# A change to a kernel

A Trainium2 kernel in raw Bass. Each change is traced through the code before it is run; then its result is given, and at the end why.

## The inputs

From the reference program:

~~~python
D_MODEL = 1024
BATCH = 1
SEQ = 512
DEPTH = 2
GROUP_WIDTH = D_MODEL // 4
N_GROUP_HEADS = 4
HEAD_DIM = GROUP_WIDTH // N_GROUP_HEADS
SC_KERNEL = 3
CF_KERNEL = 31
FFN_KERNEL = 3
MOBA_BLOCK = 256
MOBA_TOPK = 3
QUERY_BLOCK = 128
ROPE_THETA = 500000.0
ROPE_DIM = HEAD_DIM // 4
MLA_Q_RANK = 3 * GROUP_WIDTH // 2
MLA_KV_RANK = GROUP_WIDTH // 2
MLA_NOPE_DIM = HEAD_DIM
MLA_ROPE_DIM = HEAD_DIM // 2
MLA_V_DIM = HEAD_DIM
D_FF = ((8 * D_MODEL // 3 + 127) // 128) * 128
EPS = 1e-6
NEG = -1e30
SC_COLS = 3 * GROUP_WIDTH
CF_COLS = 2 * GROUP_WIDTH
MOBA_COLS = 3 * GROUP_WIDTH
MLA_COLS = MLA_Q_RANK + MLA_KV_RANK + MLA_ROPE_DIM
IN_COLS = SC_COLS + CF_COLS + MOBA_COLS + MLA_COLS
SPLITS = (SC_COLS, SC_COLS + CF_COLS, SC_COLS + CF_COLS + MOBA_COLS)
MIX_WIDTH = 4 * GROUP_WIDTH
kernel_name = "hybrid_parallel_conv_moba_mla_block"
_drawn_inputs = setup_inputs
def setup_inputs(seed: int = 0) -> dict:
    key = jax.random.key(seed)
    ks = jax.random.split(key, 20)
    f32 = jnp.float32
    def nrm(k, shape, scale):
        return jax.random.normal(k, shape, f32) * scale
    def gain(k, shape):
        return 1.0 + 0.02 * jax.random.normal(k, shape, f32)
    L = DEPTH
    return {
        "x": jax.random.normal(ks[0], (BATCH, SEQ, D_MODEL), f32),
        "norm_mix_pre": gain(ks[1], (L, D_MODEL)),
        "norm_mix_post": gain(ks[2], (L, D_MODEL)),
        "norm_ffn_pre": gain(ks[3], (L, D_MODEL)),
        "norm_ffn_post": gain(ks[4], (L, D_MODEL)),
        "w_in": nrm(ks[5], (L, D_MODEL, IN_COLS), D_MODEL ** -0.5),
        "conv_a": nrm(ks[6], (L, SC_KERNEL, GROUP_WIDTH), SC_KERNEL ** -0.5),
        "conv_b": nrm(ks[7], (L, CF_KERNEL, GROUP_WIDTH), CF_KERNEL ** -0.5),
        "conv_b_bias": nrm(ks[8], (L, GROUP_WIDTH), 0.01),
        "ln_b_gain": gain(ks[9], (L, GROUP_WIDTH)),
        "ln_b_bias": nrm(ks[10], (L, GROUP_WIDTH), 0.01),
        "mla_q_norm": gain(ks[11], (L, MLA_Q_RANK)),
        "mla_kv_norm": gain(ks[12], (L, MLA_KV_RANK)),
        "w_uq": nrm(ks[13], (L, MLA_Q_RANK, N_GROUP_HEADS * (MLA_NOPE_DIM + MLA_ROPE_DIM)), MLA_Q_RANK ** -0.5),
        "w_ukv": nrm(ks[14], (L, MLA_KV_RANK, N_GROUP_HEADS * (MLA_NOPE_DIM + MLA_V_DIM)), MLA_KV_RANK ** -0.5),
        "w_out": nrm(ks[15], (L, MIX_WIDTH, D_MODEL), MIX_WIDTH ** -0.5),
        "w_ffn_up": nrm(ks[16], (L, D_MODEL, 2 * D_FF), D_MODEL ** -0.5),
        "conv_ffn": nrm(ks[17], (L, FFN_KERNEL, 2 * D_FF), FFN_KERNEL ** -0.5),
        "w_ffn_down": nrm(ks[18], (L, D_FF, D_MODEL), D_FF ** -0.5),
    }
def setup_inputs(seed=0):
    import zlib
    import numpy as np
    out = dict(_drawn_inputs(seed))
    spreads = {}
    factors = {'norm_ffn_post': 3.274,
     'conv_b_bias': 4.33,
     'ln_b_gain': 10.462,
     'ln_b_bias': 35.045,
     'mla_q_norm': 8.0,
     'mla_kv_norm': 8.0}
    for name, (base, spread) in spreads.items():
        noise = np.random.default_rng([zlib.crc32(name.encode()), seed]).standard_normal(out[name].shape)
        drawn = base * np.exp(spread * noise) if base else spread * noise
        out[name] = __import__('jax').numpy.asarray(drawn.astype(out[name].dtype))
    for name, factor in factors.items():
        out[name] = (out[name] * factor).astype(out[name].dtype)
    return out
~~~

## The kernel

This version passes the check below. Parts that the changes do not touch are left out, as marked.

~~~python
import concourse.bass as bass
from concourse import mybir
from contextlib import ExitStack
P = 128
T = 512
TC = T // P
D = 1024
KD = D // P
HALF = D // 2
DEPTH = 2
GW = 256
HEADS = 4
DH = 64
MLA_ROPE = 32
MLA_QK = DH + MLA_ROPE
Q_RANK, KV_RANK = 384, 128
D_FF = 2816
NF = D_FF // P
EPS = 1e-6
MASKED = -1e30
MOBA_SCALE = DH ** -0.5
MLA_SCALE = MLA_QK ** -0.5
# ... lines 23 to 48 left out
U_UKV, U_UR, U_UQ = 21, 22, 23
U_OUT = 24
U_UP = U_OUT + 2 * KD
U_DOWN = U_UP + 2 * NF
NU = U_DOWN + 2 * NF
RAW, SPLIT = 3, 4
LEAD = 3
# ... lines 56 to 71 stand in the diff
    if g in LATE_BANKS:
# ... lines 73 to 82 stand in the diff
def bank_user(g, bank):
    if bank == CF_BANK:
# ... lines 85 to 95 left out
    return sum(SQUARES[e] for e in EVENTS[:EVENTS.index(ev)])
# ... lines 97 to 99 left out
def rms_no(l, stage, what, c):
# ... lines 101 to 103 left out
        return TC + l * 16 + 8 + c
    return TC + l * 16 + stage * 8 + RMS_ORDER.index((what, c))
# ... lines 106 to 116 stand in the diff
    bf16 = mybir.dt.bfloat16
    ALU = mybir.AluOpType
    ACT = mybir.ActivationFunctionType
    def fp(ap):
        return ap.bitcast(f32)
    with ExitStack() as ctx:
        def sem(name):
            return ctx.enter_context(nc.semaphore(name))
        at = [-(-nc.sbuf_base // 32) * 32]
        def place(name, shape, dt, offset=None, width=4):
            size = width
            for n in shape[1:]:
                size *= n
            if offset is None:
                offset = at[0]
                at[0] += -(-size // 32) * 32
            return nc.alloc_sbuf_tensor_at(name, shape, dt, offset=offset)
        x = place("x", [P, TC, D], f32)
        xn = place("xn", [P, KD, 2, T], f32r)
        slots_at = at[0]
        hid = place("hid", [P, NF, 2, T], f32r)
        SLOT = 2 * T * 4
        raw = place("raw", [P, RAW, 8 * P], f32)
# ... lines 140 to 146 stand in the diff
        var = place("var", [P, TC], f32)
        rstd = place("rstd", [P, TC], f32)
        ln_var = place("ln_var", [P, TC], f32)
        ln_rstd = place("ln_rstd", [P, TC], f32)
        power = place("power", [P, TC], f32)
# ... lines 152 to 165 stand in the diff
        th = place("th", [P, T], f32, tmp_at + 4096)
        yt = place("yt", [P, 2, HALF], f32, tmp_at)
# ... lines 168 to 170 left out
        Y_SLOT = dict(a=0, b=2, c=4, d=6)
        QM, KM, VM, VL, CQN, CKVN, PT = 8, 10, 12, 14, 16, 19, 16
        def slot(n):
# ... lines 174 to 186 stand in the diff
        shuf = place("shuf", [P, T], f32, slot(Y_SLOT["d"] + 1))
        kr_tok = place("kr_tok", [P, TC, MLA_QK], f32, slot(21))
        cf_th = place("cf_th", [P, 2, T], f32, slot(Y_SLOT["c"]))
        kr = place("kr", [P, 2, T], f32r, slot(Y_SLOT["c"] + 1))
        ml_rot = place("ml_rot", [P, T], f32, slot(Y_SLOT["d"]))
        ml_shuf = place("ml_shuf", [P, T], f32, slot(Y_SLOT["d"]) + 4 * T)
        ln_sq = place("ln_sq", [P, 2, T], f32, slot(Y_SLOT["d"] + 1))
# ... lines 194 to 199 stand in the diff
        ml_k = [xn[:, HEADS + h, :, :] for h in range(HEADS)]
        ps = ctx.enter_context(nc.psum_tensor("ps", [P, 8, T], f32))
# ... lines 202 to 208 left out
        rope_in = sem("rope_in")
        raw_in = [sem(f"raw_in{s}") for s in range(RAW)]
# ... lines 211 to 216 stand in the diff
        rms_var = sem("rms_var")
# ... lines 218 to 224 left out
        group_done = sem("group_done")
# ... lines 226 to 249 left out
        y_ready = sem("y_ready")
# ... lines 251 to 253 left out
        rot_hi = sem("rot_hi")
        qk_ready = sem("qk_ready")
# ... lines 256 to 266 left out
        kr_hi = sem("kr_hi")
        kr_lo = sem("kr_lo")
        kr_placed = sem("kr_placed")
        keys_moved = sem("keys_moved")
        queries_moved = sem("queries_moved")
        rope_ready = sem("rope_ready")
        rope_placed = sem("rope_placed")
        qn_hi = sem("qn_hi")
        qn_ready = sem("qn_ready")
        kn_hi = sem("kn_hi")
        kn_ready = sem("kn_ready")
        q_taken = sem("q_taken")
        score_done = sem("score_done")
        masked = sem("masked")
        exp_done = sem("exp_done")
        inv_done = sem("inv_done")
        prob_done = sem("prob_done")
# ... lines 284 to 290 stand in the diff
        tanh_done = sem("tanh_done")
# ... lines 292 to 325 left out
        ROWS = 2 * (KD - 1) + 2 * (NF - 1)
        def released(l, u):
# ... lines 328 to 334 stand in the diff
                    return y_done, l * 2 * TC + 2 * half + 2
                return row_done, l * ROWS + half * (KD - 1) + k + 1
# ... lines 337 to 345 left out
        def split_hi(act, l, u):
            l, u = l + u // NU, u % NU
            if l == DEPTH:
                return
            nk, n = unit_shape(u)
            r, turn = (l * NU + u) % RAW, (l * NU + u) // RAW
            act.wait_ge(raw_in[r], 16 * (turn + 1))
            if l * NU + u >= SPLIT:
                s, count = released(*divmod(l * NU + u - SPLIT, NU))
                act.wait_ge(s, count)
            act.activation(wsp[:, u % SPLIT, 0, 0:nk * n], raw[:, r, 0:nk * n], ACT.Copy).then_inc(hi_done, 1)
        def split_lo(eng, l, u):
            l, u = l + u // NU, u % NU
            if l == DEPTH:
                return
            nk, n = unit_shape(u)
            eng.wait_ge(hi_done, l * NU + u + 1)
            eng.tensor_tensor(wsp[:, u % SPLIT, 1, 0:nk * n], raw[:, (l * NU + u) % RAW, 0:nk * n],
                              fp(wsp[:, u % SPLIT, 0, 0:nk * n]), ALU.subtract).then_inc(lo_done, 1)
# ... lines 365 to 378 left out
        def _(sp):
# ... lines 380 to 417 left out
            for table, tile in zip(rope_tables, (rope_c, rope_d)):
                sp.dma_start(tile[:, :, :], table.rearrange("s p t -> p s t")).then_inc(rope_in, 16)
            for l in range(DEPTH):
                for u in range(NU):
                    if l == 0 and u < RAW:
                        continue
                    load(l, u)
# ... lines 425 to 431 stand in the diff
                        sp.wait_ge(row_done, l * ROWS + 2 * (KD - 1) + NF - 1 + 2)
# ... lines 433 to 436 left out
            for c in range(TC):
                sp.wait_ge(x_done, (2 * DEPTH - 1) * TC + c + 1)
# ... lines 439 to 441 left out
        def _(pe):
            def product(dst, a, b, start, stop):
                pe.matmul(dst, a[0], b[0], start=start, stop=False, skip_group_check=True)
                pe.matmul(dst, a[0], b[1], start=False, stop=False, skip_group_check=True)
                return pe.matmul(dst, a[1], b[0], start=False, stop=stop, skip_group_check=True)
# ... lines 447 to 458 left out
            def bank_free(l, g):
                if g < G_QK:
                    s, count = (cf_tanh if g % 2 == 0 else glu_done), l * 2 + g // 2 + 1
                elif g < G_V:
                    s, count = qk_taken, l * 4 + g - G_QK + 1
                elif g < G_CKV:
                    s, count = vm_ready, l * 2 + g - G_V + 1
                elif g == G_CKV:
                    s, count = lat_in, l * 4 + 1
                elif g == G_KR:
                    s, count = kr_taken, l + 1
                elif g < G_SC:
                    s, count = lat_in, l * 4 + G_CQ.index(g) + 2
                elif g < G_MK:
                    c, kind = divmod(g - G_SC, 3)
                    s, count = (sc_gate, sc_prod, sc_val)[kind], l * 2 + c + 1
                elif g < G_MV:
                    s, count = kn_ready, l * 2 + g - G_MK + 1
                elif g < G_MR:
# ... lines 478 to 487 stand in the diff
            def bank_taken_over(l, g, bank=None):
                user = bank_user(g, bank_of(g) if bank is None else bank)
# ... lines 490 to 498 left out
            def first_groups(l, n, stage, u0, g0):
                for half in range(2):
                    cols = slice(half * 2 * P, (half + 1) * 2 * P)
                    pe.wait_ge(xl_done, n * 2 * TC + 4 * half + 4)
                    for j in range(4):
                        weights_ready(l, u0 + j)
                        last = dense(u0 + j, bank_of(g0 + j), [(a[:, cols], b[:, cols]) for a, b in x_pairs], cols=cols)
                        if half:
                            last.then_inc(group_done, 1)
# ... lines 508 to 511 left out
            def row_product(l, u, k, nk, stage, half):
# ... lines 513 to 519 stand in the diff
                                       k == 0, k == nk - 1)
                    if k == nk - 1:
                        last.then_inc(y_done, 1)
                if k < nk - 1:
                    last.then_inc(row_done, 1)
# ... lines 525 to 555 left out
            for l in range(DEPTH):
# ... lines 557 to 620 left out
                dense(U_UR, bank_of(G_MR), latents).then_inc(group_done, 1)
                weights_ready(l, U_UQ)
                for i in range(2):
                    g = G_MQ + i
# ... lines 625 to 705 stand in the diff
                for j in range(4, 2 * NF):
                    weights_ready(l, U_UP + j)
                    bank_free(l, G_UP + j - 4)
                    dense(U_UP + j, bank_of(G_UP + j), x_pairs).then_inc(group_done, 1)
# ... lines 710 to 719 left out
        def _(pool):
            pool.memset(ident[:, :], 0.0).then_inc(ident_set, 1)
            pool.memset(causal[:, :], 0.0).then_inc(ident_set, 1)
            pool.memset(ones[:, :], 1.0).then_inc(ident_set, 1)
# ... lines 724 to 730 stand in the diff
            def sums(ev, l):
# ... lines 732 to 746 left out
            for l in range(DEPTH):
# ... lines 748 to 759 left out
                pool.wait_ge(q_taken, l + 1)
# ... lines 761 to 779 stand in the diff
                            token_rsqrt(rms_no(l, stage, what, c))
        @block.vector
        def _(dve):
# ... lines 783 to 792 left out
            def group_ready(g, l):
                dve.wait_ge(group_done, l * NG + g + 1)
# ... lines 795 to 861 left out
            for l in range(DEPTH):
# ... lines 863 to 865 left out
                def rotate(e, shuf_, table, half, rows_, g, taken, count):
                    mask = [(j + half) % (2 * half) if j < 2 * half else j for j in range(32)]
                    src = ps[rows_, bank_of(g), :]
                    dve.tensor_tensor(e, src, table[rows_, 0, :], ALU.mult)
                    dve.stream_shuffle(shuf_, src, mask).then_inc(taken, 1)
# ... lines 871 to 873 left out
                    return dve.tensor_tensor(e, e, shuf_, ALU.add)
# ... lines 875 to 881 stand in the diff
                    dve.tensor_tensor(dst[:, 1, :], sc_w[:, :], fp(dst[:, 0, :]), ALU.subtract).then_inc(y_ready, 1)
                cf_j = 0
                for g in range(G_MK):
# ... lines 885 to 888 left out
                    if G_V < g <= G_V + 2:
                        i = g - 1 - G_V
                        dve.wait_ge(vm_hi, l * 2 + i + 1)
                        dve.tensor_tensor(vm[:, 1, 2 * i:2 * i + 2, :], val_at(i, 0, GW),
# ... lines 893 to 900 stand in the diff
                        scale_ready("ckv", l)
                        dve.tensor_tensor(lat[:, 3, :], lat[:, 3, :], ps[:, STAT, :], ALU.mult).then_inc(lat_norm, 1)
                    if g == 18:
                        dve.wait_ge(lat_hi, l * 4 + 1)
                        dst = hid[:, CKVN]
# ... lines 906 to 984 left out
                    for _ in range(CF_VECTOR.get(g, 0)):
# ... lines 986 to 995 left out
                        else:
                            st.wait()
                            dve.scalar_tensor_tensor(cf_out[:, 0, :], cf_u[:, 0, j:j + T], col(l, "conv_b", 2 * j),
                                                     ps[:, CF_BANK, :], ALU.mult, ALU.add).then_inc(cf_conv, 1)
                own(sc_val, l * 2 + 2)
# ... lines 1001 to 1008 stand in the diff
                    dve.tensor_tensor(vl[:, 1, 2 * half:2 * half + 2, :],
                                      ps[:, bank_of(G_MV + half), :].rearrange("p (c d) -> p c d", c=2),
                                      fp(vl[:, 0, 2 * half:2 * half + 2, :]), ALU.subtract).then_inc(vl_ready, 1)
# ... lines 1012 to 1015 left out
                for i in range(2):
# ... lines 1017 to 1054 stand in the diff
                dve.wait_ge(gain_in, 16 + l * 64 + 32)
                for n in range(KD):
# ... lines 1057 to 1153 left out
        def _(act):
# ... lines 1155 to 1186 left out
            def group_ready(g, l):
                act.wait_ge(group_done, l * NG + g + 1)
# ... lines 1189 to 1199 left out
            split_hi(act, 0, 2)
# ... lines 1201 to 1206 stand in the diff
                    act.wait_ge(rot_done, l * 5 + n + 1)
                    if n < 4:
# ... lines 1209 to 1215 stand in the diff
                def latent(j, g):
                    group_ready(g, l)
                    act.activation(lat[:, j, :], ps[:, bank_of(g), :], ACT.Copy).then_inc(lat_in, 1)
                cf_j = 0
                for g in range(G_MK):
# ... lines 1221 to 1234 left out
                    for _ in range(CF_SCALAR.get(g, 0)):
                        j, cf_j = cf_j, cf_j + 1
                        if j == 0:
                            act.wait_ge(glu_done, l * 2 + 2)
                            act.activation(cf_out[:, 1, :], cf_u[:, 1, 0:T], ACT.Identity, scale=col(l, "conv_b", 1),
                                           bias=col(l, "conv_b_bias", 1)).then_inc(cf_prod, 1)
# ... lines 1241 to 1243 left out
                        act.activation(cf_tmp[:, j % 2, :], cf_u[:, 1, j:j + T], ACT.Copy,
# ... lines 1245 to 1251 stand in the diff
                        latent(G_CQ.index(g - 1), g - 1)
# ... lines 1253 to 1285 left out
                    if g >= G_SC and (g - G_SC) % 3 == 0:
                        c = (g - G_SC) // 3
                        if c:
                            act.wait_ge(y_ready, l * 4 + 1)
                        group_ready(g, l)
                        act.activation(sc_w[:, :], ps[:, bank_of(g), :], ACT.Copy).then_inc(sc_gate, 1)
# ... lines 1292 to 1298 stand in the diff
                    act.activation(vl[:, 0, 2 * half:2 * half + 2, :],
                                   ps[:, bank_of(G_MV + half), :].rearrange("p (c d) -> p c d", c=2),
                                   ACT.Copy).then_inc(vl_hi, 1)
# ... lines 1302 to 1335 stand in the diff
                for n in range(KD):
# ... lines 1337 to 1404 left out
    half = dim // 2
# ... lines 1406 to 1440 left out
~~~

## The check

Each version is built for the chip and then run in the instruction-level simulator with its race detector on. The run must end, and the outputs must be finite and agree with the reference within bounds. A version can fail by a data race, a semaphore race, a deadlock, NaN or inf, wrong values, a read of memory that it has not written, or a refusal by the build. The simulator fills memory that was never written with NaN and refuses most reads of bytes that still belong to an earlier tile. The race detector takes semaphore waits and drains, with what follows from them, as order. Queue order serves between TensorE's matmuls and transposes, except in the row-tile case below; on another engine it does not order a compute instruction's write after an earlier compute instruction's read, whatever the distance. It also counts as data races, when nothing orders them, two engines on one PSUM bank and 32-partition quadrant, reads included; two matmuls from different row tiles of one tiling mode into one bank and quadrant; and two Pool instructions in which different Q7 cores both read or both write the same 16 partitions, the cores being counted from each operand's start partition. A wait on an engine's compute instruction covers its earlier compute instructions. Most reads of SBUF or PSUM bytes last written under another tensor's name are refused, padding included.

## Change 1, to the kernel above

~~~diff
--- before.py
+++ after.py
@@ -56,16 +56,16 @@
 assert NU % SPLIT == 0
 G_CF, G_QK, G_V, G_CKV, G_KR, G_SC = 0, 4, 8, 10, 12, 15
 G_CQ = (11, 13, 14)
-G_MK, G_MV, G_MR, G_MQ, G_PV = 21, 23, 25, 26, 28
-G_UP = 36
+G_MK, G_MV, G_MR, G_MQ = 21, 23, 25, 26
+G_UP = 28
 NG = G_UP + 2 * NF
-STAT, SCORE0, PT_BANKS = 4, 5, (2, 3)
+STAT, SCORE_BANKS, PT_BANKS = 4, (5, 6, 7, 4), (2, 3)
 RING = (0, 1, 2, 3, 5, 6)
 CF_BANK = 7
 VAL_BANKS = (2, 3, STAT, 5)
 LATE_BANKS = {G_CKV: 6, G_CQ[0]: 0, G_KR: 3}
 LATENT_BANKS = (5, 3, 6, 7, 0, 1, 2)
-PV_BANKS = (0, 1, 7)
+PV_BANKS = (0, 1)
 UP_BANKS = (4, 5, 6, 7)
 MIX, FFN = 0, 1
 def bank_of(g):
@@ -73,10 +73,8 @@
         return LATE_BANKS[g]
     if g < G_MK:
         return RING[g % len(RING)]
-    if g < G_PV:
+    if g < G_UP:
         return LATENT_BANKS[g - G_MK]
-    if g < G_UP:
-        return PV_BANKS[(g - G_PV) % 3]
     return UP_BANKS[(g - G_UP) % 4]
 def banks_of(g):
     return VAL_BANKS[2 * (g - G_V):2 * (g - G_V) + 2] if g in (G_V, G_V + 1) else (bank_of(g),)
@@ -106,11 +104,28 @@
 CF_VECTOR = {3: 2, 4: 1, 5: 1, 6: 1, 7: 1, 8: 4, 9: 4, 10: 4, 11: 2, 12: 4, 13: 4, 14: 3}
 CF_SCALAR = {3: 1, **{g: 3 for g in range(4, 14)}}
 assert sum(CF_VECTOR.values()) == CF_TAPS and sum(CF_SCALAR.values()) == CF_TAPS
-N_ATT = 2 * HEADS * TC
-NPROB = 3
+PARTS = ((0, 1), (2,), (3,))
+NP = len(PARTS)
+N_HEAD = 2 * HEADS
+N_UNIT = N_HEAD * NP
+N_ROW = N_HEAD * TC
+NPROB = 5
+WARM_UNITS = N_UNIT // 2
 TRAIL = 3
-VALUES_AFTER = (3, 5, 6)
+VALUES_AT, PV_TAKEN = (4, 5), 6
 ATT_TAIL = TRAIL + 5
+OUT_HI, OUT_LO = (8, 11, 14), (9, 10, 12, 13, 15, 16)
+OUT_EARLY = {N_UNIT + 1: 0, N_UNIT + 2: 1}
+PT_POS = (0, 3, 1, 2)
+def unit(t):
+    return divmod(t, NP)
+def head_of(turn):
+    return turn ^ 1
+def chunks_of(t):
+    h, part = unit(t)
+    return [(slice((c == 1) * P, ((c == 1) + c + 1) * P), h * TC + c) for c in PARTS[part]]
+def blocks_of(t):
+    return sum(c + 1 for c in PARTS[unit(t)[1]])
 def hybrid_trunk_kernel(nc, inp, rope_tables, out):
     f32 = mybir.dt.float32
     f32r = mybir.dt.float32r
@@ -140,7 +155,8 @@
         wsp = place("wsp", [P, SPLIT, 2, 8 * P], f32r)
         ident = place("ident", [P, P], f32)
         ones = place("ones", [P, P], f32)
-        causal = place("causal", [P, T], f32)
+        ident_r = place("ident_r", [P, P], f32r)
+        causal_r = place("causal_r", [P, P], f32r)
         rope_c = place("rope_c", [P, 2, T], f32)
         rope_d = place("rope_d", [P, 2, T], f32)
         vec_all = place("vec_all", [P, DEPTH, NVEC], f32)
@@ -152,14 +168,13 @@
         ssq = place("ssq", [P, 16], f32)
         rms_v = place("rms_v", [P, 16], f32)
         rms_r = place("rms_r", [P, 16], f32)
-        negmax = place("negmax", [P, N_ATT], f32)
-        rowsum = place("rowsum", [P, N_ATT], f32)
-        rowinv = place("rowinv", [P, N_ATT], f32)
+        negmax = place("negmax", [P, N_ROW], f32)
+        rowsum = place("rowsum", [P, N_ROW], f32)
+        rowinv = place("rowinv", [P, N_ROW], f32)
         tmp_at = at[0]
         cf_out = place("cf_out", [P, 2, T], f32, tmp_at)
         sc_u = place("sc_u", [P, T + 2], f32, tmp_at + 4096)
         sq = place("sq", [P, 2, T], f32, tmp_at + 10240)
-        sm = place("sm", [P, 2, T], f32, tmp_at + 10240)
         prob = place("prob", [P, NPROB, T], f32, tmp_at + 4096)
         c_g = place("c_g", [P, T], f32, tmp_at)
         c_v = place("c_v", [P, T], f32, tmp_at + 2048)
@@ -174,13 +189,10 @@
             return slots_at + n * SLOT
         vm = hid[:, VM:VM + 2, :, :].rearrange("p a b t -> p (a b t)").rearrange("p (s c d) -> p s c d", s=2, c=TC)
         vl = hid[:, VL:VL + 2, :, :].rearrange("p a b t -> p (a b t)").rearrange("p (s c d) -> p s c d", s=2, c=TC)
-        pt_early = hid[:, PT:PT + 2, :, :].rearrange("p a b t -> p (a b t)")\
-            .rearrange("p (n s k t) -> p n s k t", n=2, s=2, k=2)
-        pt_late = hid[:, PT + 2:PT + 6, :, :].rearrange("p a b t -> p (a b t)")\
-            .rearrange("p (n s k t) -> p n s k t", n=2, s=2, k=4)
-        def pt_of(h, c, s):
-            tile = pt_early if c < 2 else pt_late
-            return tile[:, h % 2, s, 0:c + 1, (c % 2) * P:(c % 2 + 1) * P]
+        pt = hid[:, PT:PT + 6, :, :].rearrange("p a b t -> p (a b t)").rearrange("p (n s k t) -> p n s k t", n=2, s=2, k=12)
+        def pt_of(t, s):
+            h, part = unit(t)
+            return pt[:, h % 2, s, part:part + NP * blocks_of(t) - NP + 1:NP, :]
         cf_u = place("cf_u", [P, 2, T + CF_TAPS - 1], f32, slot(VL))
         sc_w = place("sc_w", [P, T], f32, slot(VL) + 5120)
         rot = place("rot", [P, 2, T], f32, slot(Y_SLOT["d"]))
@@ -194,6 +206,7 @@
         ml_rope = place("ml_rope", [P, 2, T], f32r, slot(Y_SLOT["d"] + 1))
         cf_tmp = place("cf_tmp", [P, 2, T], f32, slot(CQN + 2))
         lat = place("lat", [P, 4, T], f32, slot(20))
+        causal = place("causal", [P, P], f32, slot(PT))
         rows = place("rows", [P, DEPTH, 2, P], f32, slot(4))
         gains = [place("gain_mix", [P, 2, D], f32, slot(QM)), place("gain_ffn", [P, 2, D], f32, slot(0))]
         ml_q = [xn[:, h, :, :] for h in range(HEADS)]
@@ -211,6 +224,7 @@
         ident_set = sem("ident_set")
         hi_done = sem("hi_done")
         lo_done = sem("lo_done")
+        lo_half = sem("lo_half")
         vt_done = sem("vt_done")
         vec_set = sem("vec_set")
         ssq_done = sem("ssq_done")
@@ -284,7 +298,9 @@
         pt_done = sem("pt_done")
         pt_hi = sem("pt_hi")
         pt_ready = sem("pt_ready")
+        pv_done = sem("pv_done")
         pv_hi = sem("pv_hi")
+        mask_set = sem("mask_set")
         pv_ready = sem("pv_ready")
         tap_done = sem("tap_done")
         taps_done = sem("taps_done")
@@ -328,7 +344,7 @@
             if u < U_UKV:
                 return group_done, l * NG + (G_CKV if U_VAL <= u < U_CKV else u if u in (U_CKV, U_CQ) else u + 1)
             if u < U_OUT:
-                return group_done, l * NG + (G_MR, G_MQ, G_PV)[u - U_UKV]
+                return group_done, l * NG + (G_MR, G_MQ, G_UP)[u - U_UKV]
             if u < U_UP:
                 half, k = divmod(u - U_OUT, KD)
                 if k == KD - 1:
@@ -425,7 +441,7 @@
                     if u == U_OUT + RAW - 1:
                         place_heads(l)
                     if u == U_OUT + 4:
-                        sp.wait_ge(score_done, l * N_ATT + N_ATT // 2)
+                        sp.wait_ge(score_done, l * N_UNIT + N_UNIT // 2)
                         load_gain(MIX, 0, "norm_mix_post", l)
                         load_gain(MIX, 1, "norm_ffn_pre", l)
                     if u == U_DOWN + NF + 5:
@@ -478,10 +494,8 @@
                     s, count = vl_ready, l * 2 + g - G_MV + 1
                 elif g == G_MR:
                     s, count = q_taken, l + 1
-                elif g < G_PV:
+                elif g < G_UP:
                     s, count = qn_ready, l * 2 + g - G_MQ + 1
-                elif g < G_UP:
-                    s, count = pv_ready, l * 2 * HEADS + g - G_PV + 1
                 else:
                     s, count = taps_done, l * 2 * NF + g - G_UP + 1
                 pe.wait_ge(s, count)
@@ -513,7 +527,8 @@
                 weights_ready(l, u)
                 w = weights(u)
                 for c in (2 * half, 2 * half + 1):
-                    t = slice(c * P, (c + 1) * P)
+                    at_ = PT_POS[c] if stage == MIX and k >= KD // 2 else c
+                    t = slice(at_ * P, (at_ + 1) * P)
                     for f in range(2):
                         last = product(ps[:, y_bank(stage, c) + f, :], (hid[:, k, 0, t], hid[:, k, 1, t]),
                                        (w[:, 0, 0, f * HALF:(f + 1) * HALF], w[:, 1, 0, f * HALF:(f + 1) * HALF]),
@@ -625,81 +640,100 @@
                     bank_taken_over(l, g)
                     dense(U_UQ, bank_of(g), latents, c0=i * P).then_inc(group_done, 1)
                 def scores(t):
-                    h, c = divmod(t, TC)
-                    if t < 2:
-                        bank_free(l, (G_MK, G_MV)[t])
+                    turn, part = unit(t)
+                    h = head_of(turn)
+                    bank = SCORE_BANKS[t % 4]
+                    if t < 3:
+                        bank_free(l, (G_MK, G_MV, G_MV + 1)[t])
+                    elif t > 3:
+                        pe.wait_ge(exp_done, l * N_UNIT + t - 3)
+                    if h < HEADS:
+                        r = slice(DH * (h % 2), DH * (h % 2) + DH)
+                        q, k = hid[:, QM + h // 2], hid[:, KM + h // 2]
                     else:
-                        pe.wait_ge(masked, l * N_ATT + t - 1)
-                    if h < HEADS:
-                        r0 = DH * (h % 2)
-                        q, k = hid[:, QM + h // 2], hid[:, KM + h // 2]
-                        r = slice(r0, r0 + DH)
-                    else:
-                        if c == 0:
-                            if t == N_ATT // 2:
-                                pe.wait_ge(keys_moved, (l + 1) * 32)
-                                pe.wait_ge(queries_moved, (l + 1) * 32)
-                                pe.wait_ge(kr_placed, (l + 1) * 64)
-                                pe.wait_ge(rope_placed, (l + 1) * 64)
+                        if t == N_UNIT // 2:
+                            pe.wait_ge(keys_moved, (l + 1) * 32)
+                            pe.wait_ge(queries_moved, (l + 1) * 32)
+                            pe.wait_ge(kr_placed, (l + 1) * 64)
+                            pe.wait_ge(rope_placed, (l + 1) * 64)
                         q, k = ml_q[h - HEADS], ml_k[h - HEADS]
                         r = slice(0, MLA_QK)
-                    n = (c + 1) * P
-                    product(ps[:, SCORE0 + t % 2, 0:n], (q[r, 0, c * P:n], q[r, 1, c * P:n]),
-                            (k[r, 0, 0:n], k[r, 1, 0:n]), True, True).then_inc(score_done, 1)
+                    if part == 0:
+                        pe.matmul(ps[:, bank, :].rearrange("p (c k) -> p c k", c=2)[:, :, 0:P], ident_r[:, :],
+                                  causal_r[:, :].unsqueeze(1).broadcast_to([P, 2, P]), start=True, stop=False,
+                                  skip_group_check=True)
+                    else:
+                        pe.matmul(ps[:, bank, (part + 1) * P:(part + 2) * P], ident_r[:, :], causal_r[:, :],
+                                  start=True, stop=False, skip_group_check=True)
+                    for c, (cols, _) in zip(PARTS[part], chunks_of(t)):
+                        last = product(ps[:, bank, cols], (q[r, 0, c * P:(c + 1) * P], q[r, 1, c * P:(c + 1) * P]),
+                                       (k[r, 0, 0:(c + 1) * P], k[r, 1, 0:(c + 1) * P]), False, True)
+                    last.then_inc(score_done, 1)
+                def keep_clock(bank):
+                    pe.matmul(ps[:, bank, :], ident_r[:, :], vm[:, 0, 0:2, :].rearrange("p c d -> p (c d)"),
+                              start=True, stop=True, skip_group_check=True)
                 def transposes(t):
-                    c = t % TC
-                    pe.wait_ge(prob_done, l * N_ATT + t + 1)
+                    bank = PT_BANKS[t % 2]
                     if t >= 2:
-                        pe.wait_ge(pt_ready, l * N_ATT + t - 1)
-                    else:
-                        bank_free(l, (G_MQ + 1, G_MK + 1)[t])
-                    for kc in range(c + 1):
-                        last = pe.transpose(ps[:, PT_BANKS[t % 2], kc * P:(kc + 1) * P],
-                                            prob[:, t % NPROB, kc * P:(kc + 1) * P], ident[:, :])
+                        pe.wait_ge(pt_ready, l * N_UNIT + t - 1)
+                    elif t == 0:
+                        bank_free(l, G_MQ + 1)
+                    if t < WARM_UNITS:
+                        keep_clock(bank)
+                    pe.wait_ge(prob_done, l * N_UNIT + t + 1)
+                    for b in range(blocks_of(t)):
+                        last = pe.transpose(ps[:, bank, b * P:(b + 1) * P], prob[:, t % NPROB, b * P:(b + 1) * P],
+                                            ident[:, :])
                     last.then_inc(pt_done, 1)
-                def values(h, part):
-                    g = G_PV + h
-                    late = part > 0
-                    if part < 2:
-                        pe.wait_ge(pt_ready, l * N_ATT + TC * h + (TC if late else 2))
+                def values(turn, part):
+                    h, bank = head_of(turn), PV_BANKS[turn // 2 % 2]
                     if part == 0:
-                        bank_free(l, g - 3 if h >= 3 else (G_MR, G_MQ, G_MV + 1)[h])
+                        pe.wait_ge(pt_ready, l * N_UNIT + NP * (turn + 1))
+                        if turn in (0, 2):
+                            bank_free(l, (G_MR, G_MQ)[turn // 2])
+                        elif turn % 2 == 0:
+                            pe.wait_ge(pv_ready, l * HEADS + turn // 2 - 1)
                     v = vm if h < HEADS else vl
-                    c0 = (h % HEADS) // 2 * P
-                    tile, q0, kcs = (pt_late, 2, (0, 1) if part == 1 else (2, 3)) if late else (pt_early, 0, (0, 1))
-                    for kc in kcs:
-                        skip = max(kc - q0, 0) * P
-                        last = product(ps[:, bank_of(g), q0 * P + skip:(q0 + 2) * P],
-                                       [v[:, s, kc, c0:c0 + P] for s in range(2)],
-                                       [tile[:, h % 2, s, kc, skip:2 * P] for s in range(2)],
-                                       kc == 0, kc == q0 + 1)
-                    if part == 2:
-                        last.then_inc(group_done, 1)
-                def keep_clock():
-                    pe.matmul(ps[:, STAT, :], hid[:, QM, 0, 0:P], hid[:, KM, 0, :], start=True, stop=True,
-                              skip_group_check=True)
+                    c0, m = h % HEADS // 2 * P, P if h % 2 else DH
+                    for kc in (2 * part, 2 * part + 1):
+                        first, end = ((0, 4), (1, 4), (1, 3), (2, 3))[kc]
+                        probs = [pt[:, turn % 2, s, NP * kc + first:NP * kc + end, :].rearrange("p k t -> p (k t)")
+                                 for s in range(2)]
+                        last = product(ps[0:m, bank, first * P:end * P], [v[:, s, kc, c0:c0 + m] for s in range(2)], probs,
+                                       kc == 0, kc == 3)
+                    if part:
+                        last.then_inc(pv_done, 1)
+                def out_row(half, k):
+                    if half == 0 and k == 0:
+                        pe.wait_ge(y_ready, l * 4 + 4)
+                        pe.wait_ge(exp_done, (l + 1) * N_UNIT)
+                    if half == 0 and k >= KD // 2:
+                        pe.wait_ge(pv_ready, l * HEADS + k - KD // 2 + 1)
+                    if half == 1 and k == 0:
+                        pe.wait_ge(pt_ready, (l + 1) * N_UNIT)
+                    row_product(l, U_OUT + half * KD + k, k, KD, MIX, half)
                 pe.wait_ge(qk_ready, l * 4 + 4)
-                for t in range(N_ATT + ATT_TAIL):
-                    if t < N_ATT:
+                if l == 0:
+                    pe.wait_ge(mask_set, 2)
+                for t in range(N_UNIT + ATT_TAIL):
+                    if t < N_UNIT:
                         scores(t)
-                    for _ in range(2 if t < TRAIL else 1 if t < N_ATT // 2 else 0):
-                        keep_clock()
-                    if TRAIL <= t < N_ATT + TRAIL:
+                    if t < TRAIL:
+                        if t == 0:
+                            bank_free(l, G_MK + 1)
+                        for _ in range(2):
+                            keep_clock(PT_BANKS[1])
+                    for h in range(N_HEAD):
+                        if t - TRAIL - NP * h in VALUES_AT:
+                            values(h, VALUES_AT.index(t - TRAIL - NP * h))
+                    if TRAIL <= t < N_UNIT + TRAIL:
                         transposes(t - TRAIL)
-                    for part, after in enumerate(VALUES_AFTER):
-                        h, r = divmod(t - TRAIL - after, TC)
-                        if r == 0 and 0 <= h < 2 * HEADS:
-                            values(h, part)
-                pe.wait_ge(y_ready, l * 4 + 4)
-                pe.wait_ge(masked, (l + 1) * N_ATT)
-                bank_free(l, G_PV + 6)
+                    if t in OUT_EARLY:
+                        out_row(0, OUT_EARLY[t])
                 for half in range(2):
                     for k in range(KD):
-                        if half == 0 and k == KD - 1:
-                            bank_free(l, G_PV + 7)
-                        if half == 1 and k == 0:
-                            pe.wait_ge(pt_ready, (l + 1) * N_ATT)
-                        row_product(l, U_OUT + half * KD + k, k, KD, MIX, half)
+                        if half or k >= len(OUT_EARLY):
+                            out_row(half, k)
                         if half == 1 and k in (4, 6):
                             transposes_x(2 * l + 1, MIX, (k - 4) // 2)
                 first_groups(l, 2 * l + 1, MIX, U_UP, G_UP)
@@ -724,7 +758,7 @@
             pool.wait_ge(ident_set, 3)
             pool.affine_select(out=ident[:, :], in_=ident[:, :], compare_op=ALU.not_equal, fill=1.0, base=0,
                                pattern=[[-1, P]], channel_multiplier=1).then_inc(ident_set, 1)
-            pool.affine_select(out=causal[:, T - P:T], in_=causal[:, T - P:T], compare_op=ALU.is_ge, fill=MASKED,
+            pool.affine_select(out=causal[:, :], in_=causal[:, :], compare_op=ALU.is_ge, fill=MASKED,
                                base=0, pattern=[[-1, P]], channel_multiplier=1).then_inc(ident_set, 1)
             pool.memset(power[:, :], -0.5).then_inc(ident_set, 1)
             pool.wait_ge(ident_set, 6)
@@ -761,19 +795,28 @@
                 pool.tensor_tensor(ml_shuf[:, :], ml_shuf[:, :], rope_d[:, 1, :], ALU.mult).then_inc(rot_sin, 1)
                 pool.wait_ge(rot_sin, l + 1)
                 pool.tensor_tensor(ml_rot[:, :], ml_rot[:, :], ml_shuf[:, :], ALU.add).then_inc(rot_done, 1)
-                for t in range(N_ATT):
-                    n = (t % TC + 1) * P
-                    pool.wait_ge(inv_done, l * N_ATT + t + 1)
-                    pool.tensor_tensor(prob[:, t % NPROB, 0:n], prob[:, t % NPROB, 0:n],
-                                       rowinv[:, t:t + 1].to_broadcast([P, n]), ALU.mult).then_inc(prob_done, 1)
+                def out_lo_part(i, part):
+                    u = U_OUT + i
+                    cols = slice(part * HALF, (part + 1) * HALF)
+                    pool.wait_ge(hi_done, l * NU + u + 1)
+                    if part:
+                        pool.wait_ge(lo_half, l * LEAD + i + 1)
+                        pool.wait_ge(lo_done, l * NU + u)
+                    pool.tensor_tensor(wsp[:, u % SPLIT, 1, cols], raw[:, (l * NU + u) % RAW, cols],
+                                       fp(wsp[:, u % SPLIT, 0, cols]), ALU.subtract)\
+                        .then_inc(lo_done if part else lo_half, 1)
+                for t in range(N_UNIT):
+                    pool.wait_ge(inv_done, l * N_UNIT + t + 1)
+                    for cols, row in chunks_of(t):
+                        last = pool.tensor_tensor(prob[:, t % NPROB, cols], prob[:, t % NPROB, cols],
+                                                  rowinv[:, row:row + 1].to_broadcast([P, cols.stop - cols.start]), ALU.mult)
+                    last.then_inc(prob_done, 1)
                     if t == 2:
                         pool.wait_ge(rot_hi, l * 5 + 5)
                         pool.tensor_tensor(ml_rope[:, 1, :], ml_rot[:, :], fp(ml_rope[:, 0, :]), ALU.subtract)\
                             .then_inc(rope_ready, 1)
-                    if t in (15, 19, 23):
-                        u = U_OUT + (t - 15) // 4
-                        pool.wait_ge(lo_done, l * NU + u)
-                        split_lo(pool, l, u)
+                    if t in OUT_LO:
+                        out_lo_part(*divmod(OUT_LO.index(t), 2))
                 for stage in (MIX, FFN):
                     for what, c in RMS_ORDER:
                         if what == "y" or (l, stage) != (DEPTH - 1, FFN):
@@ -875,7 +918,8 @@
                 def rot_lo(n):
                     dve.wait_ge(rot_hi, l * 5 + n + 1)
                     dst, e = hid[:, (QM, KM, QM + 1, KM + 1)[n]], rot[:, n % 2, :]
-                    dve.tensor_tensor(dst[:, 1, :], e, fp(dst[:, 0, :]), ALU.subtract).then_inc(qk_ready, 1)
+                    dve.scalar_tensor_tensor(dst[:, 1, :], e, MOBA_SCALE if n % 2 else 1.0, fp(dst[:, 0, :]),
+                                             ALU.mult, ALU.subtract).then_inc(qk_ready, 1)
                 def group_a_lo(c):
                     dve.wait_ge(y_hi, l * 4 + 3 * c + 1)
                     dst = hid[:, Y_SLOT["a"] + c]
@@ -893,8 +937,8 @@
                                           fp(vm[:, 0, 2 * i:2 * i + 2, :]), ALU.subtract).then_inc(vm_ready, 1)
                     if g == G_KR + 2:
                         dve.wait_ge(kr_hi, l + 1)
-                        dve.tensor_tensor(kr[DH:MLA_QK, 1, :], rot[DH:MLA_QK, 0, :], fp(kr[DH:MLA_QK, 0, :]),
-                                          ALU.subtract).then_inc(kr_lo, 1)
+                        dve.scalar_tensor_tensor(kr[DH:MLA_QK, 1, :], rot[DH:MLA_QK, 0, :], MLA_SCALE,
+                                                 fp(kr[DH:MLA_QK, 0, :]), ALU.mult, ALU.subtract).then_inc(kr_lo, 1)
                     if g in (14, 18):
                         event_var("ckv" if g == 14 else "cq", l)
                     if g == 17:
@@ -1001,8 +1045,8 @@
                 group_a_lo(1)
                 for i in range(2):
                     dve.wait_ge(kn_hi, l * 2 + i + 1)
-                    dve.tensor_tensor(ml_k[2 * i][:, 1, :], ps[:, bank_of(G_MK + i), :], fp(ml_k[2 * i][:, 0, :]),
-                                      ALU.subtract).then_inc(kn_ready, 1)
+                    dve.scalar_tensor_tensor(ml_k[2 * i][:, 1, :], ps[:, bank_of(G_MK + i), :], MLA_SCALE,
+                                             fp(ml_k[2 * i][:, 0, :]), ALU.mult, ALU.subtract).then_inc(kn_ready, 1)
                 own(y_ready, l * 4 + 4)
                 for half in range(2):
                     dve.wait_ge(vl_hi, l * 2 + half + 1)
@@ -1017,38 +1061,28 @@
                     dve.wait_ge(qn_hi, l * 2 + i + 1)
                     dve.tensor_tensor(ml_q[2 * i][:, 1, :], ps[:, bank_of(G_MQ + i), :], fp(ml_q[2 * i][:, 0, :]),
                                       ALU.subtract).then_inc(qn_ready, 1)
-                def head_rows(h):
-                    return slice(DH * (h % 2), DH * (h % 2) + DH)
-                for t in range(N_ATT + ATT_TAIL):
-                    if t < N_ATT:
-                        c = t % TC
-                        n = (c + 1) * P
-                        dve.wait_ge(ident_set, 6)
-                        dve.wait_ge(score_done, l * N_ATT + t + 1)
-                        if t >= 2:
-                            dve.wait_ge(exp_done, l * N_ATT + t - 1)
-                        dve.tensor_tensor_reduce(out=sm[:, t % 2, 0:n], in0=ps[:, SCORE0 + t % 2, 0:n],
-                                                 in1=causal[:, T - n:T],
-                                                 scale=-(MOBA_SCALE if t < N_ATT // 2 else MLA_SCALE), scalar=3e38,
-                                                 op0=ALU.add, op1=ALU.min, accum_out=negmax[:, t:t + 1])\
-                           .then_inc(masked, 1)
-                    if 1 <= t <= N_ATT:
-                        s = t - 1
-                        dve.wait_ge(exp_done, l * N_ATT + s + 1)
-                        dve.reciprocal(rowinv[:, s:s + 1], rowsum[:, s:s + 1]).then_inc(inv_done, 1)
-                    if TRAIL <= t < N_ATT + TRAIL:
+                for t in range(N_UNIT + ATT_TAIL):
+                    if t < N_UNIT:
+                        dve.wait_ge(score_done, l * N_UNIT + t + 1)
+                        for cols, row in chunks_of(t):
+                            last = dve.reduce_max(out=negmax[:, row:row + 1], in_=ps[:, SCORE_BANKS[t % 4], cols],
+                                                  axis=mybir.AxisListType.X, negate=True)
+                        last.then_inc(masked, 1)
+                    if 1 <= t <= N_UNIT:
+                        first, end = chunks_of(t - 1)[0][1], chunks_of(t - 1)[-1][1] + 1
+                        dve.wait_ge(exp_done, l * N_UNIT + t)
+                        dve.reciprocal(rowinv[:, first:end], rowsum[:, first:end]).then_inc(inv_done, 1)
+                    if TRAIL <= t < N_UNIT + TRAIL:
                         s = t - TRAIL
-                        c = s % TC
-                        dve.wait_ge(pt_hi, l * N_ATT + s + 1)
-                        src = ps[:, PT_BANKS[s % 2], 0:(c + 1) * P].rearrange("p (k t) -> p k t", t=P)
-                        dve.tensor_tensor(pt_of(s // TC, c, 1), src, fp(pt_of(s // TC, c, 0)), ALU.subtract)\
-                           .then_inc(pt_ready, 1)
-                    h, r = divmod(t - TRAIL - VALUES_AFTER[2] - 2, TC)
-                    if r == 0 and 0 <= h < 2 * HEADS:
-                        dst = hid[head_rows(h), Y_SLOT["c"] + h // 2]
-                        dve.wait_ge(pv_hi, l * 2 * HEADS + h + 1)
-                        dve.tensor_tensor(dst[:, 1, :], ps[head_rows(h), bank_of(G_PV + h), :], fp(dst[:, 0, :]),
-                                          ALU.subtract).then_inc(pv_ready, 1)
+                        dve.wait_ge(pt_hi, l * N_UNIT + s + 1)
+                        src = ps[:, PT_BANKS[s % 2], 0:blocks_of(s) * P].rearrange("p (k t) -> p k t", t=P)
+                        dve.tensor_tensor(pt_of(s, 1), src, fp(pt_of(s, 0)), ALU.subtract).then_inc(pt_ready, 1)
+                    h, r = divmod(t - TRAIL - PV_TAKEN - 1, NP)
+                    if r == 0 and h % 2 == 1 and 0 < h < N_HEAD:
+                        dst = hid[:, Y_SLOT["c"] + h // 2]
+                        dve.wait_ge(pv_hi, l * HEADS + h // 2 + 1)
+                        dve.tensor_tensor(dst[:, 1, :], ps[:, PV_BANKS[h // 2 % 2], :], fp(dst[:, 0, :]), ALU.subtract)\
+                           .then_inc(pv_ready, 1)
                 dve.wait_ge(lo_done, l * NU + U_OUT + LEAD)
                 for n in range(KD):
                     split_lo(dve, l, U_OUT + n + LEAD)
@@ -1201,6 +1235,9 @@
             split_hi(act, 0, 3)
             normed_hi(-1, FFN, 2)
             normed_hi(-1, FFN, 3)
+            act.wait_ge(ident_set, 6)
+            act.activation(ident_r[:, :], ident[:, :], ACT.Copy).then_inc(mask_set, 1)
+            act.activation(causal_r[:, :], causal[:, :], ACT.Copy).then_inc(mask_set, 1)
             for l in range(DEPTH):
                 act.wait_ge(vec_set, l + 1)
                 def rot_hi_part(n):
@@ -1209,7 +1246,7 @@
                         dst, e = hid[:, (QM, KM, QM + 1, KM + 1)[n]], rot[:, n % 2, :]
                     else:
                         dst, e = ml_rope, ml_rot[:, :]
-                    act.activation(dst[:, 0, :], e, ACT.Copy).then_inc(rot_hi, 1)
+                    act.activation(dst[:, 0, :], e, ACT.Copy, scale=MOBA_SCALE if n in (1, 3) else 1.0).then_inc(rot_hi, 1)
                 def group_a_hi(c):
                     act.wait_ge(sc_val, l * 2 + c + 1)
                     act.activation(hid[:, Y_SLOT["a"] + c, 0, :], sc_w[:, :], ACT.Copy).then_inc(y_hi, 1)
@@ -1245,7 +1282,8 @@
                                        scale=col(l, "conv_b", 2 * j + 1)).then_inc(cf_prod, 1)
                     if g == G_KR + 1:
                         act.wait_ge(kr_done, l + 1)
-                        act.activation(kr[DH:MLA_QK, 0, :], rot[DH:MLA_QK, 0, :], ACT.Copy).then_inc(kr_hi, 1)
+                        act.activation(kr[DH:MLA_QK, 0, :], rot[DH:MLA_QK, 0, :], ACT.Copy, scale=MLA_SCALE)\
+                            .then_inc(kr_hi, 1)
                     if g == 11:
                         latent(3, G_CKV)
                     if g - 1 in G_CQ:
@@ -1292,7 +1330,8 @@
                 group_a_hi(1)
                 for i in range(2):
                     group_ready(G_MK + i, l)
-                    act.activation(ml_k[2 * i][:, 0, :], ps[:, bank_of(G_MK + i), :], ACT.Copy).then_inc(kn_hi, 1)
+                    act.activation(ml_k[2 * i][:, 0, :], ps[:, bank_of(G_MK + i), :], ACT.Copy, scale=MLA_SCALE)\
+                        .then_inc(kn_hi, 1)
                 act.wait_ge(y_ready, l * 4 + 4)
                 for half in range(2):
                     group_ready(G_MV + half, l)
@@ -1302,34 +1341,32 @@
                 for i in range(2):
                     group_ready(G_MQ + i, l)
                     act.activation(ml_q[2 * i][:, 0, :], ps[:, bank_of(G_MQ + i), :], ACT.Copy).then_inc(qn_hi, 1)
-                for t in range(N_ATT + ATT_TAIL):
-                    if TRAIL <= t < N_ATT + TRAIL:
+                for t in range(N_UNIT + ATT_TAIL):
+                    if TRAIL <= t < N_UNIT + TRAIL:
                         s = t - TRAIL
-                        h, c = divmod(s, TC)
-                        if c == 0 and h >= 2:
-                            group_ready(G_PV + h - 2, l)
-                        act.wait_ge(pt_done, l * N_ATT + s + 1)
-                        act.activation(pt_of(h, c, 0),
-                                       ps[:, PT_BANKS[s % 2], 0:(c + 1) * P].rearrange("p (k t) -> p k t", t=P),
-                                       ACT.Copy).then_inc(pt_hi, 1)
-                    if t < N_ATT:
-                        n = (t % TC + 1) * P
+                        if unit(s)[0] >= 2:
+                            act.wait_ge(pv_done, l * N_HEAD + unit(s)[0] - 1)
+                        act.wait_ge(pt_done, l * N_UNIT + s + 1)
+                        act.activation(pt_of(s, 0), ps[:, PT_BANKS[s % 2], 0:blocks_of(s) * P]
+                                       .rearrange("p (k t) -> p k t", t=P), ACT.Copy).then_inc(pt_hi, 1)
+                    if t < N_UNIT:
                         if t >= NPROB:
-                            act.wait_ge(pt_done, l * N_ATT + t - NPROB + 1)
-                        act.wait_ge(masked, l * N_ATT + t + 1)
-                        act.activation(prob[:, t % NPROB, 0:n], sm[:, t % 2, 0:n], ACT.Exp, bias=negmax[:, t:t + 1],
-                                       scale=-1.0, accum_out=rowsum[:, t:t + 1]).then_inc(exp_done, 1)
+                            act.wait_ge(pt_done, l * N_UNIT + t - NPROB + 1)
+                        act.wait_ge(masked, l * N_UNIT + t + 1)
+                        for cols, row in chunks_of(t):
+                            last = act.activation(prob[:, t % NPROB, cols], ps[:, SCORE_BANKS[t % 4], cols], ACT.Exp,
+                                                  bias=negmax[:, row:row + 1], accum_out=rowsum[:, row:row + 1])
+                        last.then_inc(exp_done, 1)
                     if t == 1:
                         rot_hi_part(4)
-                    if t in (12, 16, 20):
-                        split_hi(act, l, U_OUT + (t - 12) // 4)
-                    h, r = divmod(t - TRAIL - VALUES_AFTER[2] - 1, TC)
-                    if r == 0 and 0 <= h < 2 * HEADS:
-                        rr = slice(DH * (h % 2), DH * (h % 2) + DH)
-                        group_ready(G_PV + h, l)
-                        if h == 2:
+                    if t in OUT_HI:
+                        split_hi(act, l, U_OUT + OUT_HI.index(t))
+                    h, r = divmod(t - TRAIL - PV_TAKEN, NP)
+                    if r == 0 and h % 2 == 1 and 0 < h < N_HEAD:
+                        act.wait_ge(pv_done, l * N_HEAD + h + 1)
+                        if h == 3:
                             act.wait_ge(kr_placed, (l + 1) * 64)
-                        act.activation(hid[rr, Y_SLOT["c"] + h // 2, 0, :], ps[rr, bank_of(G_PV + h), :], ACT.Copy)\
+                        act.activation(hid[:, Y_SLOT["c"] + h // 2, 0, :], ps[:, PV_BANKS[h // 2 % 2], :], ACT.Copy)\
                            .then_inc(pv_hi, 1)
                 for n in range(KD):
                     split_hi(act, l, U_OUT + n + LEAD)
~~~

### Trace

1. The hunks in order.
 - Constants: G_PV is gone, G_UP is 28, there are four score banks (5,6,7,4), and PV_BANKS is (0,1). Work comes in units PARTS ((0,1),(2,),(3,)), 24 per layer, with NPROB 5.
 - Tiles: `ident_r` and `causal_r` are added, `causal` moves to slot 16, `sm` goes, `prob` grows to 5, and `pt` gets a 12-block layout.
 - Semaphores: `lo_half`, `pv_done`, `mask_set`. Release and gain waits are renumbered.
 - `row_product` reads slots 4 to 7 through PT_POS.
 - PE: mask matmul plus scores, `keep_clock` into PT banks, paired heads per PV bank, two early output rows.
 - Pool: half splits. DVE: `reduce_max` from PSUM, scaled low parts. ACT: scaled high parts, Exp from PSUM.

2. Space. `causal` frees 2048 bytes and the two new tiles take 512 each, so the total falls. `prob` spans tmp_at+4096 to +14336, exactly the old `prob` plus `sm`. Slots 3 and 4 overlie `sq`, whose earlier users belong to the statistics ahead of the latent groups; `sm` took those bytes at t=0, while ACT first takes them at unit 3. After attention, `sq` follows output rows issued after transposes(23).

3. Who writes the mask? Pool memsets `causal`, waits `ident_set` 3, then selects; the count reaches 3+2+1=6. ACT waits 6 and copies both tiles, and PE waits `mask_set` 2 for l=0. Slot 16 is later CQN in `hid`, written after latent events that follow newer ACT instructions, so the old reads are covered. Layer 1 uses only the persistent copies. Start-up writers of slot 16 in left-out lines are not visible.

4. Score layout. Part 0 has chunk 0 at 0:128 and chunk 1 at 128:384. The mask view with c=2 has columns 0:128 and 256:384, the two diagonal blocks. Parts 1 and 2 mask 256:384 and 384:512. Could columns 128:256 accumulate old data, since all products use start=False? The Trainium skill's PSUM page says a first matmul clears the bits of the whole 2 KiB bank over its quadrants. The mask has M=128, so all four quadrants clear, and the first matmul of chunk 1's product overwrites 128:256 while adding to the mask at 256:384. Zero times -1e30 stays zero; no NaN.

5. Row tiles. The mask has K=128; head 1 uses rows 64:128, head 0 rows 0:64, both with K=64. Is that two row tiles of one mode in a bank? For these heads mask and product are in different tiling modes, heads 4 to 7 start at row 0 like the mask, and all products of one unit share one tile. Reuse by another head waits `exp_done`. No rule given is broken.

6. Score banks. t=0,1,2 wait on G_MK (5), G_MV (6), G_MV+1 (7). t=3 takes bank 4 without a wait; its last reader scaled `lat`, which the G_MK and G_MQ products depended on, and those precede. t=4 waits exp_done 1, the unit in bank 5; t=23 waits 20, unit 19, bank 4. DVE reads first, `masked` follows its last chunk, then ACT reads, so two engines never share a bank.

7. Numbers. `negate=True` gives -max, and Exp(s - max) is right only if the scores carry the scale, here through the keys. `rot_hi_part` scales n=1,3 and `rot_lo` uses `n % 2`: KM and KM+1. `kr` and `ml_k` have MLA_SCALE in both high and low parts; n=4, the query rope, has 1.0. Every score is scaled once.

8. Transposed blocks. Part 0 gives k=0,3,6: (c0,kc0),(c1,kc0),(c1,kc1). Part 1 gives 1,4,7; part 2 gives 2,5,8,11. For kc=0, k 0:4 is c0,c2,c3,c1, matching PT_POS (0,3,1,2). kc=1 takes k=4,5,6 for c2,c3,c1; kc=2 takes 7,8; kc=3 takes 11. No unwritten block is read, and the size 2*2*12*128=6144 matches six slots. `row_product` undoes the order only for k>=4, the attention slots.

9. Value pairs. Turn 0 is head 1, m=128, rows 0:64 being unwanted. Turn 1 is head 0, m=64, start=True on kc=0, which clears and overwrites quadrants 0 and 1 only, leaving head 1 in rows 64:128. ACT reads after pv_done 2. Turn 4 returns to bank 0 after pv_ready 1; turn 6 to bank 1 after 2.

10. `pt` reuse. ACT at turn k waits pv_done k-1, covering turns through k-2. For k=2 that is t=9, while PE issues values(0,1) at t=8. DVE's low part follows pt_hi. For the last turn values run at t=28,29, ACT at 30, DVE at 31, inside the 32 trips.

11. Cycle check. PE at t=12 needs prob_done 10 (unit 9); Pool's prob(9) precedes its out_lo at t=9, and split_hi 0 sits in ACT trip 8. Exp(t) waits unit t-5, transposed at PE trip t-2. transposes(t) waits unit t-2, finished in DVE trip t+1. At PE t=25 all 24 exps need only transposes through 20, since ACT copies unit 20 ahead of the last exp. Scores t=12 need the placed heads, and `rope_ready` comes at Pool t=2. No cycle closes in printed lines.

12. Pool halves. Part 1 waits for `lo_half` and the previous `lo_done`, so each lo_done covers a whole unit: 3 per layer, as DVE's wait for U_OUT+LEAD expects. Prior use of the wsp slot is covered by `hi_done` after `released`. Counts (25,26,28) cover U_UKV, U_UR and U_UQ.

13. `keep_clock` writes bank 3 after bank_free(G_MK+1), later banks after pt_ready; bank 2 waits G_MQ+1. It reads `vm`, written before the value banks were reused. The QM gain load at score_done 12 follows the last MoBA score, so dropping QM from `keep_clock` matters and holds.

14. Output rows. exp_done 24 frees banks 4 to 7. Rows 4 to 7 wait on pv_ready 1 to 4, and half 1 waits on pt_ready 24 for banks 2 and 3, with 0 and 1 freed by pv_ready 4. `y_bank` is left out; the old waits fit this split. Slot 5 still waits kr_placed before head 3's pair; slots 6 and 7 follow PE's rope_placed wait.

15. Operands: ScalarE and VectorE read PSUM, with one PSUM input each; Pool touches SBUF only. Nothing found fails. The riskiest access is the accumulation onto the mask in a shared bank, closed by the mask's `start=True` over four quadrants and the `exp_done` wait. Remaining risk lies in left-out lines and row-tile treatment. The forecast is a pass.

Verdict before the run: it passes the check (chance of passing: 80 in 100).

### Result

The version passed the check.

## Why change 1 passed

A near version was refused by the build:

~~~text
AssertionError: matmul: the stationary operand (lhsT) lowers to [[22656, 128], [10240, 2], [1, 64]], which must be a [K, M] pattern with exactly one free dimension (got 3 dims including the partition dim); slice or rearrange lhsT so its free dims merge (the compiler back end: "RHS AP can only have one free dimension")
  line 466, in hybrid_trunk_kernel: @block.tensor
  line 735, in _: values(h, VALUES_AT.index(t - TRAIL - NP * h))
  line 709, in values: last = product(out, [v_padded(h, s, kc) for s in range(2)], probs,
  line 469, in product: pe.matmul(dst, a[0], b[0], start=start, stop=False, skip_group_check=True)
~~~

From that version to this one (the hunks that bear on the fault; 7 others are left out):

~~~diff
--- before.py
+++ after.py
@@ -120,4 +120,6 @@
 def unit(t):
     return divmod(t, NP)
+def head_of(turn):
+    return turn ^ 1
 def chunks_of(t):
     h, part = unit(t)
@@ -194,13 +194,4 @@
             h, part = unit(t)
             return pt[:, h % 2, s, part:part + NP * blocks_of(t) - NP + 1:NP, :]
-        SPAN = DH + NF * 2 * T
-        span = place("span", [P, SPAN + DH], f32r, slots_at - 4 * DH)
-        zeros = [place("zeros_a", [P, DH], f32r, slots_at - 4 * DH), place("zeros_b", [P, DH], f32r, slots_at + NF * SLOT)]
-        def v_padded(h, s, kc):
-            v = DH + (VM if h < HEADS else VL) * 2 * T + s * TC * GW + kc * GW + h % HEADS * DH
-            row = list(span[:, :].ap)[0]
-            if h % 2:
-                return bass.AP(span[:, :].tensor, span[:, :].offset, [row, [v, 2], [1, DH]])
-            return bass.AP(span[:, :].tensor, span[:, :].offset + v, [row, [SPAN - v, 2], [1, DH]])
         cf_u = place("cf_u", [P, 2, T + CF_TAPS - 1], f32, slot(VL))
         sc_w = place("sc_w", [P, T], f32, slot(VL) + 5120)
@@ -694,19 +686,20 @@
                                             ident[:, :])
                     last.then_inc(pt_done, 1)
-                def values(h, part):
-                    bank = PV_BANKS[h // 2 % 2]
+                def values(turn, part):
+                    h, bank = head_of(turn), PV_BANKS[turn // 2 % 2]
                     if part == 0:
-                        pe.wait_ge(pt_ready, l * N_UNIT + NP * (h + 1))
-                        if h < 4 and h % 2 == 0:
-                            bank_free(l, (G_MR, G_MQ)[h // 2])
-                        elif h % 2 == 0:
-                            pe.wait_ge(pv_ready, l * HEADS + h // 2 - 1)
+                        pe.wait_ge(pt_ready, l * N_UNIT + NP * (turn + 1))
+                        if turn in (0, 2):
+                            bank_free(l, (G_MR, G_MQ)[turn // 2])
+                        elif turn % 2 == 0:
+                            pe.wait_ge(pv_ready, l * HEADS + turn // 2 - 1)
+                    v = vm if h < HEADS else vl
+                    c0, m = h % HEADS // 2 * P, P if h % 2 else DH
                     for kc in (2 * part, 2 * part + 1):
                         first, end = ((0, 4), (1, 4), (1, 3), (2, 3))[kc]
-                        out = ps[:, bank, first * P:end * P]
-                        probs = [pt[:, h % 2, s, NP * kc + first:NP * kc + end, :].rearrange("p k t -> p (k t)")
+                        probs = [pt[:, turn % 2, s, NP * kc + first:NP * kc + end, :].rearrange("p k t -> p (k t)")
                                  for s in range(2)]
-                        last = product(out, [v_padded(h, s, kc) for s in range(2)], probs,
-                                       h % 2 == 0 and kc == 0, h % 2 == 1 and kc == 3)
+                        last = product(ps[0:m, bank, first * P:end * P], [v[:, s, kc, c0:c0 + m] for s in range(2)], probs,
+                                       kc == 0, kc == 3)
                     if part:
                         last.then_inc(pv_done, 1)
~~~

The change puts two heads in one PSUM bank and evacuates them together. It could most easily have broken at the stationary operand that places each head on its own rows. The rule comes from the message: lhsT must be `[K, M]` "with exactly one free dimension".

The near version padded a head to 128 columns with `v_padded`, joining 64 value columns to 64 zero columns elsewhere in `span`. For h=0, s=0, kc=0, v is 64 + 12·1024 = 12352. SPAN is 22592, so the step is 10240. That is exactly the refused `[[22656, 128], [10240, 2], [1, 64]]`.

This version passes `v[:, s, kc, c0:c0 + m]`, one contiguous free dimension of 128 or 64. `head_of(turn)`, `turn ^ 1`, runs the odd head first with m=128. Its own columns land in rows 64:128, and rows 0:64 are unwanted. The even head then runs with m=64, and `kc == 0` as start. By the Trainium skill's PSUM page this clears only the two quadrants written, and the product overwrites rows 0:64 while the odd head's rows stay.

The reverse order would let the 128-row product overwrite the even head (not run). ACT reads the bank only after `pv_done` counts both turns.

On a chip. No chip run of this version is shown, and a pass in the simulator leaves that open.

The trace in hindsight. The forecast was right. Step 9 decided it: the 128-row turn goes first, and the 64-row turn restarts only quadrants 0 and 1. Step 15 checked operand memories but not the stationary pattern, whose single free dimension the near build shows to be the sharp rule. Recounted and sound: pt blocks 0,3,6 / 1,4,7 / 2,5,8,11; 6144 elements in six slots; trips 28 to 31 for the last turn. Step 3 on start-up writers of slot 16, step 6 on the last reader of bank 4 and step 14 on `y_bank` rest partly on left-out lines. The pass settles those for the checker, and likewise step 5's row-tile doubt.

To carry over. When two heads are packed into one PSUM bank through the matmul's stationary operand, check that each lhsT slice has one free dimension, and that the wider product runs before the narrower one that restarts part of its rows.
